# A change to a kernel

A Trainium2 kernel in raw Bass. Each change is traced through the code before it is run; then its result is given, and at the end why.

## The inputs

From the reference program:

~~~python
D_MODEL = 1024
BATCH = 1
SEQ = 256
DEPTH = 2
HEAD_DIM = 64
MEM_HEADS = 4
MEM_WIDTH = MEM_HEADS * HEAD_DIM
SB_HEADS = (D_MODEL - MEM_WIDTH) // (2 * HEAD_DIM)
MOBA_HEADS = SB_HEADS
SB_WIDTH = SB_HEADS * HEAD_DIM
MOBA_WIDTH = MOBA_HEADS * HEAD_DIM
MIX_WIDTH = SB_WIDTH + MOBA_WIDTH + MEM_WIDTH
IN_COLS = 4 * SB_WIDTH + 4 * MOBA_WIDTH + 2 * MEM_WIDTH
MEM_LEN = 256
SB_BLOCK = 128
MOBA_BLOCK = 256
MOBA_TOPK = 3
MOBA_Q_CHUNK = 64
ROPE_THETA = 500000.0
ROPE_DIMS = HEAD_DIM // 4
NORM_EPS = 1e-6
NEG_INF = -1e30
DEPTH_2 = 1
BLOCK = 128
N_META = 16
META_PAD = BLOCK - N_META
WINDOW = 128
ROPE_THETA_2 = 10000.0
RMS_EPS = 1e-6
NEG_INF_2 = -1e30
SWA_Q_HEADS = 16
SWA_KV_HEADS = 4
SWA_GROUP = SWA_Q_HEADS // SWA_KV_HEADS
SWA_WIDTH = SWA_Q_HEADS * HEAD_DIM
DIFF_HEADS = 8
DIFF_V_DIM = 2 * HEAD_DIM
DIFF_WIDTH = DIFF_HEADS * DIFF_V_DIM
D_FF = ((8 * D_MODEL // 3 + 255) // 256) * 256
QA_COLS = SWA_Q_HEADS * HEAD_DIM
KA_COLS = SWA_KV_HEADS * HEAD_DIM
def setup_inputs(seed=0):
    out = dict(first_inputs(seed))
    for name, value in second_inputs(seed + 1).items():
        if name != "x":
            out[name + "_2"] = value
    return out
def setup_inputs(seed=0):
    import zlib
    import numpy as np
    out = dict(_drawn_inputs(seed))
    spreads = {}
    factors = {'norm_g': 3.161,
     'mem_norm_g': 8.0,
     'attn_sink_2': 64.0,
     'diff_subln_gain_2': 3.383,
     'post_mix_gain_2': 3.394,
     'pre_ffn_gain_2': 3.45,
     'post_ffn_gain_2': 16.605}
    for name, (base, spread) in spreads.items():
        noise = np.random.default_rng([zlib.crc32(name.encode()), seed]).standard_normal(out[name].shape)
        drawn = base * np.exp(spread * noise) if base else spread * noise
        out[name] = __import__('jax').numpy.asarray(drawn.astype(out[name].dtype))
    for name, factor in factors.items():
        out[name] = (out[name] * factor).astype(out[name].dtype)
    return out
~~~

## The kernel

This version passes the check below. Parts that the changes do not touch are left out, as marked.

~~~python
import math
from contextlib import ExitStack
import numpy as np
import concourse.bass as bass
from concourse import mybir
F32 = mybir.dt.float32
F32R = mybir.dt.float32r
BF16 = mybir.dt.bfloat16
ACT = mybir.ActivationFunctionType
ALU = mybir.AluOpType
AX = mybir.AxisListType
P = 128
D = 1024
T = 256
NT = T // P
KC = D // P
DEPTH = 2
DH = 64
MEM_HEADS = 4
MEMW = MEM_HEADS * DH
SBW = (D - MEMW) // 2
ROPE1 = DH // 4
THETA1, THETA2 = 500000.0, 10000.0
EPS = 1e-6
NEG = -1e30
META = 16
KVH = 4
QA, KA, VA = 1024, 256, 256
QB = KB = VB = 1024
IN2 = QA + KA + VA + QB + KB + VB + 2 * D
DIFF_HEADS = 8
DFF = ((8 * D // 3 + 255) // 256) * 256
LAMBDA_INIT = 0.8 - 0.6 * math.exp(-0.3 * 0)
SCALE = DH ** -0.5
NSLOT = 5
NRAW = 4
UK = 2
NSTAGE = 3
NGAIN = 2
SMALL_BANK = 6
SMALL = 6
SPLIT_AHEAD = 3
SPLIT_LAST = ("diff", "mb", "wo", "bswa", "mkv")
C_ID, C_TRI, C_ONE = 0, 128, 256
# ... lines 45 to 48 left out
C_COSM = C_SIN2 + NT * DH
C_SINM = C_COSM + DH
C_END = C_SINM + DH
B_ID, B_SB, B_LOW, B_UP, B_END = 0, 128, 256, 384, 512
def constant_tables():
# ... lines 54 to 58 left out
    def angles(pos, theta, dims):
        inv = np.float32(theta) ** (-np.arange(dims // 2, dtype=np.float32) * np.float32(2.0)
                                    / np.float32(dims))
        a = pos.astype(np.float32)[:, None] * inv.astype(np.float32)[None, :]
        c, s = np.cos(a.astype(np.float64)), np.sin(a.astype(np.float64))
        return np.concatenate([c, c], 1), np.concatenate([-s, s], 1)
    for t in range(NT):
        c, s = angles(t * P + j, THETA1, ROPE1)
        f[:, C_COS1 + t * ROPE1:C_COS1 + (t + 1) * ROPE1] = c
        f[:, C_SIN1 + t * ROPE1:C_SIN1 + (t + 1) * ROPE1] = s
        c, s = angles(META + t * P + j, THETA2, DH)
        f[:, C_COS2 + t * DH:C_COS2 + (t + 1) * DH] = c
        f[:, C_SIN2 + t * DH:C_SIN2 + (t + 1) * DH] = s
    c, s = angles(np.arange(META), THETA2, DH)
    f[:META, C_COSM:C_COSM + DH] = c
    f[:META, C_SINM:C_SINM + DH] = s
    b = np.zeros((P, B_END), np.float32)
    b[:, B_ID:B_ID + P] = np.eye(P)
    r, c = j[:, None], j[None, :]
    b[:, B_SB:B_SB + P] = np.where(r < c, 0.0, NEG)
    b[:, B_LOW:B_LOW + P] = np.where(c <= r, 0.0, NEG)
    b[:, B_UP:B_UP + P] = np.where(r <= c, 0.0, NEG)
    return f, b
KINDS = {
    "sb": dict(n=512, q=0, k=128, v=256, g=384, heads=2, qw=128),
    "mb": dict(n=512, q=0, k=128, v=256, g=384, heads=2, qw=128),
    "mem": dict(n=512, q=0, g=256, heads=4, qw=256),
    "swa": dict(n=384, q=0, k=256, v=384, heads=4, qw=256),
    "diff": dict(n=384, q=0, k=128, v=256, heads=1, qw=128),
}
class Plan:
    def __init__(self):
        self.groups, self.steps, self.units = [], [], []
        self.bank_user = {}
        self.count = dict.fromkeys(("attn", "evac_act", "evac_dve", "jobs", "softs", "sbs", "outs", "batches",
                                    "his", "gated", "roped", "pts", "blends", "norms", "rstd", "norm_done",
                                    "groups", "silus", "turns"), 0)
    def next(self, name, n=1):
        self.count[name] += n
        return self.count[name]
    def group(self, kind, banks, units, **kw):
        g = dict(kind=kind, banks=banks, t_done=[], free=[], **kw)
        if kind in KINDS:
            g["ga"] = self.next("attn") - 1
            g["by"] = "evac_act"
        elif kind in ("mkv", "metakv"):
            g["by"] = "evac_act"
        else:
            g["by"] = None if kind in ("wo2", "fout") else "evac_dve"
        g["prev"] = [self.bank_user.get(b) for b in banks]
        for t, b in enumerate(banks):
            self.bank_user[b] = (g, t)
        g["units"] = [dict(loads=loads, operand=operand, chunks=chunks, g=g, first=(n == 0),
                           last=(n == len(units) - 1))
                      for n, (chunks, loads, operand) in enumerate(units)]
        self.groups.append(g)
        return g
SLOTS = {
    "sb": dict(turn_qk=(1,), gate=(1.25, 2.25), scores=(3, 3), later=(4, 4.5), out=(7.75, 7.5),
               turn_mix=(9,)),
    "mb": dict(turn_qk=(2.5,), gate=(2.25, 4.25), scores=(3, 4), turn_p=(4.5, 5), out=(5.5, 7),
               turn_mix=(7.5,)),
    "mem": dict(turn_qk=(1,), gate=(0.25, 2.25), scores=(1.75, 3.75, 3.75, 5.75), turn_p=(4, 6, 7, 7.75),
                out=(5.75, 6.75, 7.75, 8.75), turn_mix=(11.5,)),
    "swa": dict(turn_qk=(3.25, 2.75), scores=(4.75, 6.75, 6.75, 7.75), turn_p=(6.25, 7.25, 8.25, 9.25),
                out=(6.75, 8.25, 9.25, 10.5), turn_mix=(11.75,)),
    "diff": dict(turn_qk=(1.5, 2.5), scores=(4.25, 6), blend=(6.25,), turn_p=(7.75,), out=(8.75,),
                 turn_mix=(9.75,)),
}
def attention_slots(g):
    slots = {}
    jobs = [dict(g=g, a=a) for a in range(4)]
    for what, places in SLOTS[g["kind"]].items():
        for n, at in enumerate(places):
            if what == "turn_qk":
                s = dict(g=g, part=n)
            elif what == "gate":
                s = dict(g=g, t=n)
            elif what == "turn_mix":
                s = dict(g=g)
            else:
                s = jobs[n]
            slots.setdefault(at, []).append((what, s))
    return slots
def lay_out(timeline):
    due, steps = {}, []
    clock = 0.0
    order = []
    for what, arg in timeline:
        if what in ("unit", "unit_a") or (what == "unit_b" and arg["g"]["kind"] == "metakv"):
            order.append(arg)
    begun = ended = split = 0
    def splits(most=len(order)):
        nonlocal split
        while split < most and split < begun + SPLIT_AHEAD and split < ended + NSLOT:
            steps.append(("split", order[split]))
            split += 1
    def part(name, u):
        nonlocal clock, begun, ended
        g = u["g"]
        tile = 0 if name == "unit" or g["kind"] == "metakv" else 1
        if tile == 0:
            assert order[begun] is u
            begun += 1
        steps.append((name, u))
        if name == "unit_end":
            assert order[ended] is u
            ended += 1
        if g["kind"] not in SPLIT_LAST:
            splits()
        if u["last"] and (g["by"] or g["kind"] == "gates"):
            steps.append(("evac", dict(g=g, t=tile)))
            if g["kind"] in ("mb", "swa", "diff") and tile == 1:
                steps.append(("rope", dict(g=g)))
        if u["last"] and g["kind"] in KINDS and name == "unit_end":
            for at, some in attention_slots(g).items():
                due.setdefault(clock + 0.5 + at, []).extend(some)
        clock += 0.5
        for k in sorted(k for k in due if k <= clock):
# ... lines 178 to 180 left out
    for what, arg in timeline:
# ... lines 182 to 195 left out
        else:
            steps.append((what, arg))
    assert not due and begun == ended == split == len(order)
    return steps
def number(pl, steps):
    slot_dmas = [0] * NRAW
# ... lines 202 to 209 left out
    last_mem = None
    km_ready = 0
    other_ready = {}
    gate_before = {}
    product_done = {}
    def ring(s, free, of=""):
        n = len(ring_free)
        s[of + "bank"] = SMALL_BANK + n % 2
        s[of + "bank_free"] = ring_free[n - 2] if n >= 2 else None
        ring_free.append(free)
    for what, s in steps:
        g = s.get("g") if isinstance(s, dict) else None
        if what in ("unit", "unit_end"):
# ... lines 223 to 225 left out
            if what == "unit_end":
                s["ended"] = True
            if s["last"]:
                if tile or g["kind"] == "metakv":
# ... lines 230 to 256 left out
        elif what == "rope_meta":
            s["roped"] = pl.next("roped")
            s["ready"] = meta_kv_ready
        elif what == "gate":
            s["n"] = pl.next("gated") - 1
            s["before"] = gate_before.get(s["t"])
            gate_before[s["t"]] = s["n"] + 1
        elif what == "scores":
            s["j"] = j = pl.next("jobs") - 1
            s["p_free"] = probs_reader.get(j % 4)
            s["meta_out"] = meta_turned.get(j % 2)
            if g["kind"] == "sb":
                s["sb"] = pl.next("sbs") - 1
            else:
                s["soft"] = pl.next("softs") - 1
            if g["kind"] == "mem":
                g["km_ready"] = km_ready
            g["last_scores"] = j + 1
        elif what == "turn_qk":
            s["batch"] = pl.next("batches") - 1
            s["turned"] = pl.next("turns")
            ring(s, ("turned", s["turned"]))
            g["qk_ready"] = s["turned"]
        elif what == "turn_mk":
            s["batch"] = pl.next("batches") - 1
            s["turned"] = pl.next("turns")
            ring(s, ("turned", s["turned"]))
            km_ready = s["turned"]
            s["mem_before"] = last_mem
        elif what == "blend":
            s["blended"] = pl.next("blends")
            probs_reader[(s["j"] + 1) % 4] = ("blended", s["blended"])
        elif what == "turn_p":
            s["batch"] = pl.next("batches") - 1
            s["pt"] = pl.next("pts") - 1
            ring(s, ("pt_ready", s["pt"] + 1))
            s["pt_free"] = outs_of_pt[s["pt"] - 2] if s["pt"] >= 2 else None
            probs_reader[s["j"] % 4] = ("tp_done", s["batch"] + 1)
            if g["kind"] in ("swa", "diff"):
                meta_turned[s["j"] % 2] = s["pt"] + 1
        elif what == "out":
            s["o"] = pl.next("outs") - 1
            ring(s, ("out_used", s["o"] + 1), "out_")
            if g["kind"] == "mem":
                last_mem = g
            s["first_out"] = "last_out" not in g
# ... lines 303 to 307 left out
        elif what in ("norm", "addnorm", "metanorm"):
# ... lines 309 to 316 left out
            else:
                s["ready"] = (mem_ready if N["source"] == "mem" else x_ready)[t]
            s["rstd"] = pl.next("rstd")
            s["done"] = pl.next("norm_done")
# ... lines 321 to 328 left out
        if what in ("turn_norm", "turn_meta", "turn_f", "turn_mix"):
# ... lines 330 to 347 left out
def make_plan(W):
    pl = Plan()
    line = []
    def cols(w, rows, *ranges):
        return (w, rows, ranges)
    def add(gi):
        line.extend(("unit", u) for u in gi["units"])
    def units_of(loads_of, operand):
        return [((c, c + UK), loads_of(c), operand) for c in range(0, KC, UK)]
    def norm(what="norm", **kw):
        N = dict(**kw)
        return [(what, dict(norm=N, t=t)) for t in range(1 if what == "metanorm" else NT)]
    def norm_turns(source, dest, t):
        return [("turn_norm", dict(source=source, dest=dest, t=t, c=c)) for c in range(0, KC, 4)]
    def tile_by_tile(units, between=()):
        line.extend(("unit_a", u) for u in units)
        line.extend(between)
        line.extend(("unit_b", u) for u in units)
    w1 = [W["w_in"][layer] for layer in range(DEPTH)]
    pairs = 0
    def banks():
        nonlocal pairs
        pairs += 1
        return (0, 1) if pairs % 2 else (2, 3)
    def memory_norm():
        return (norm(source="mem", dest="mem_n"),
                [turn for t in range(NT) for turn in norm_turns("mem_n", "m", t)])
    def memory_keys(layer, extra):
        g = pl.group("mkv", banks(), units_of(
            lambda c: [(0, 1, W["w_mem_kv"][layer], c, 0, 0, 2 * MEMW)], "m"), layer=layer)
        side(g, extra)
        return ("turn_mk", dict(mkv=g))
    def side(gi, extra):
        for n, u in enumerate(gi["units"]):
            line.append(("unit", u))
            line.extend(extra.get(n, []))
    def head_group(layer, kind, p):
        base = {"sb": 0, "mb": 4 * SBW, "mem": 8 * SBW}[kind]
        if kind == "mem":
            def loads(c):
                return [(0, 1, w1[layer], c, base, 0, 512)]
            mix = [("mix", 6), ("mix", 7)]
        else:
            def loads(c):
                return [(0, 4, w1[layer], c, base + p * P, SBW, P)]
            mix = [("mix", {"sb": 0, "mb": 3}[kind] + p)]
        return pl.group(kind, banks(), units_of(loads, "h"), layer=layer, pair=p, mix=mix)
    def meta_group(n):
        c0 = ([QA] + [QA + KA + VA + QB + k * 512 for k in range(4)])[n]
        return pl.group("metakv", (n % 4,), units_of(lambda c: [(0, 1, W["w_in_2"], c, c0, 0, 512)],
                                                     "m"), n=n)
# ... lines 399 to 458 left out
        def loads(c, kv=kv):
            return [(0, 1, w2, c, kv * 256, 0, 256), (256, 2, w2, c, QA + kv * DH, KA, DH)]
# ... lines 461 to 463 left out
        def loads(c, d=d):
            return [(0, 3, w2, c, QA + KA + VA + d * P, QB, P)]
# ... lines 466 to 492 left out
        def loads(c, j=j):
            return [(0, 2, W["w_ffn_in_2"], c, j * 256, DFF, 256)]
        fin.append((j, units_of(loads, "h")))
    fo = [pl.group("fout", (n, 2 + n), [], n=n) for n in range(2)]
    def outs_of(j):
        return [dict(loads=[(0, 1, W["w_ffn_out_2"], 2 * j, n * 512, 0, 512)],
                     operand="f", chunks=(2 * j, 2 * j + UK), g=fo[n],
                     first=(j == 0), last=(j == nf - 1)) for n in range(2)]
# ... lines 501 to 528 left out
def build(nc, A, out):
    W = dict(w_in=[A["w_in"][i] for i in range(DEPTH)], w_mem_kv=[A["w_mem_kv"][i] for i in range(DEPTH)],
# ... lines 531 to 534 left out
    U, STEPS = pl.units, pl.steps
# ... lines 536 to 539 left out
    with ctx:
        def sb(name, shape, dt=F32):
            return ctx.enter_context(nc.sbuf_tensor(name, shape, dt))
        def sem(name):
            return ctx.enter_context(nc.semaphore(name))
        psum = ctx.enter_context(nc.psum_tensor("psum", [P, 8, 512], F32))
        cf = sb("cf", [P, C_END])
        cb = sb("cb", [P, B_END], BF16)
# ... lines 548 to 561 left out
        km_t = sb("km_t", [P, 2, T])
        sgate = sb("sgate", [P, 2, NT, 256])
        gtmp = sb("gtmp", [P, NT, 256])
        qk = sb("qk", [P, 2, 784])
# ... lines 566 to 588 left out
        SRC = {"x": x, "xn": xn, "mem": mem_v, "mem_n": mem_n}
# ... lines 590 to 608 left out
        turned = sem("turned")
        pt_ready = sem("pt_ready")
        turned_hi = sem("turned_hi")
        tp_done = sem("tp_done")
        scores_done = sem("scores_done")
        negmax = sem("negmax")
        probs_ready = sem("probs_ready")
# ... lines 616 to 631 left out
        dve_order = sem("dve_order")
# ... lines 633 to 635 left out
        SEM = dict(s_x0=s_x[0], s_x1=s_x[1], s_small=s_small, s_meta=s_meta,
# ... lines 637 to 640 left out
        def wait(eng, what):
            if what is not None:
                eng.wait_ge(SEM[what[0]], what[1])
        def rows(w, c):
            return w[c * P:(c + UK) * P, :].rearrange("(k p) n -> p k n", p=P)
# ... lines 646 to 653 left out
        for i, (what, s) in enumerate(STEPS):
# ... lines 655 to 684 left out
        def load_gain(eng, n):
            src, slot = gain_loads[n]
            if n >= NGAIN:
                eng.wait_ge(*gain_freed[n - NGAIN])
            eng.dma_start(gain[:, slot, :], src.partition_broadcast(P).rearrange("p a n -> p (a n)"))\
               .then_inc(s_gain[slot] if n else s_gain_first, 16)
        def bank_free(eng, g, t):
            prev = g["prev"][t]
            if prev is not None and prev[0]["by"]:
                eng.wait_ge(SEM[prev[0]["by"]], prev[0]["free"][prev[1]])
# ... lines 695 to 741 left out
        def _(pool):
            pool.wait_ge(s_x[1], 16)
            load_gain(pool, 1)
            pool.dma_start(mem_v, A["mem"][0].rearrange("(t p) d -> p t d", p=P)).then_inc(s_mem, 16)
            pool.dma_start(sinks[:, 0:16], A["attn_sink_2"].partition_broadcast(P)
                           .rearrange("p a n -> p (a n)")).then_inc(s_small, 16)
# ... lines 748 to 753 left out
            def link(ins):
                order[0] += 1
                ins.then_inc(pool_order, 1)
                pool.wait_ge(pool_order, order[0])
            pool.wait_ge(s_const, 32)
            memory_norms = 0
            for i, (what, s) in enumerate(STEPS):
                if what == "norm" and s["norm"]["source"] == "mem" and s["t"] == NT - 1:
                    memory_norms += 1
                    if memory_norms == DEPTH:
# ... lines 764 to 767 left out
                if what == "rope_meta":
                    pool.wait_ge(evac_act, s["ready"])
                    cm, smn = cf[0:META, C_COSM:C_COSM + DH], cf[0:META, C_SINM:C_SINM + DH]
                    half = DH // 2
                    n = s["n"]
                    for k0 in [0] if n == 0 else [META_KB + k * 4 * DH for k in (2 * n - 2, 2 * n - 1)]:
                        vm = meta_kv[:, k0:k0 + 4 * DH].rearrange("p (h d) -> p h d", d=DH)
                        am = rtmp[0:META, 0, 0:4 * DH].rearrange("p (h d) -> p h d", d=DH)
                        bm = rtmp[0:META, 1, 0:4 * DH].rearrange("p (h d) -> p h d", d=DH)
                        nc.gpsimd.tensor_tensor(am, vm, cm.unsqueeze(1).to_broadcast([META, 4, DH]), ALU.mult)
                        nc.gpsimd.tensor_tensor(bm[:, :, 0:half], vm[:, :, half:DH],
                                                smn[:, 0:half].unsqueeze(1).to_broadcast([META, 4, half]),
                                                ALU.mult)
                        link(nc.gpsimd.tensor_tensor(bm[:, :, half:DH], vm[:, :, 0:half],
                                                     smn[:, half:DH].unsqueeze(1).to_broadcast([META, 4, half]),
                                                     ALU.mult))
                        last = nc.gpsimd.tensor_tensor(vm, am, bm, ALU.add)
# ... lines 785 to 795 left out
                g = s["g"]
                st = stage[:, g["ga"] % NSTAGE]
                if g["kind"] == "mb":
                    v = st[:, :, 0:256].rearrange("p t (h d) -> p t h d", d=DH)
                    nh, w, half = 4, ROPE1, ROPE1 // 2
                    cos, sin = C_COS1, C_SIN1
                else:
                    nh = 5 if g["kind"] == "swa" else 4
                    v = st[:, :, 0:nh * DH].rearrange("p t (h d) -> p t h d", d=DH)
                    w, half = DH, DH // 2
# ... lines 806 to 810 left out
                for t in range(NT):
# ... lines 812 to 821 left out
                    if t < NT - 1:
                        link(last)
                if g["kind"] == "swa":
                    link(last)
                    last = nc.gpsimd.tensor_copy(st[:, :, 320:384], st[:, :, 256:320])
# ... lines 827 to 829 left out
        def _(pe):
            pe.wait_ge(s_ident, 16)
            def turn(pairs):
                for o, i, n in pairs:
                    last = nc.tensor.transpose(o, i, cf[0:n, C_ID:C_ID + n])
                last.then_inc(tp_done, 1)
            where = {}
            for i, (what, s) in enumerate(STEPS):
                if what in ("unit", "unit_end"):
# ... lines 839 to 842 left out
                    name, n = u["operand"], u["width"]
                    pe.wait_ge(turned, max(where[(name, c % KC, t)] for c in range(*u["chunks"])))
                    if u["first"]:
                        bank_free(pe, g, t)
                    bank = g["banks"][t]
                    for kk in range(UK):
                        c = (u["chunks"][0] + kk) % KC
                        for z, (sx, wx) in enumerate(((S_hi, w_hi), (S_lo, w_hi), (S_hi, w_lo))):
                            last = nc.tensor.matmul(
                                psum[:, bank, 0:n], sx[name][:, c, t * P:(t + 1) * P], wx[:, u["slot"], kk, 0:n],
                                start=u["first"] and kk == 0 and z == 0, stop=u["last"] and kk == UK - 1 and z == 2,
                                skip_group_check=True)
                    if what == "unit_end":
                        last.then_inc(unit_used, 1)
                    elif u["last"]:
                        last.then_inc(group_done, 1)
                elif what in ("turn_norm", "turn_meta"):
# ... lines 860 to 863 left out
                    if what == "turn_norm":
                        src = SRC[s["source"]]
                        turn([(psum[:, bank, k * P:(k + 1) * P],
                                  src[:, s["t"], (s["c"] + k) * P:(s["c"] + k + 1) * P], P) for k in range(4)])
                        for k in range(4):
                            where[(s["dest"], s["c"] + k, s["t"])] = s["turned"]
                    else:
                        turn([(psum[:, bank, k * META:(k + 1) * META],
                                  meta_n[:, (s["c"] + k) * P:(s["c"] + k + 1) * P], META) for k in range(4)])
                        for k in range(4):
                            where[("m", s["c"] + k, 0)] = s["turned"]
                elif what == "turn_f":
                    b = s["batch"]
                    wait(pe, s["bank_free"])
                    pe.wait_ge(evac_dve, s["f"]["free"][-1])
                    bank = s["bank"]
                    turn([(psum[:, bank, (c * NT + t) * P:(c * NT + t + 1) * P],
                              o_st[:, s["j"] % 2, t, c * P:(c + 1) * P], P)
                             for c in range(2) for t in range(NT)])
                    for c in range(2):
                        for t in range(NT):
                            where[("f", (2 * s["j"] + c) % KC, t)] = s["turned"]
                elif what == "turn_qk":
                    g = s["g"]
                    K = KINDS[g["kind"]]
                    st = stage[:, g["ga"] % NSTAGE]
                    if "roped" in g:
                        pe.wait_ge(roped, g["roped"])
                    pe.wait_ge(evac_act, g["free"][-1])
                    wait(pe, s["bank_free"])
                    bank = s["bank"]
                    if s["part"] == 0:
                        tiles = [(t, K["q"] + c * P) for c in range(K["qw"] // P) for t in range(NT)]
                        if g["kind"] in ("sb", "mb"):
                            tiles += [(t, K["k"]) for t in range(NT)]
                        turn([(psum[:, bank, n * P:(n + 1) * P], st[:, t, c0:c0 + P], P)
                              for n, (t, c0) in enumerate(tiles)])
                    else:
                        pe.wait_ge(roped, meta_roped)
                        k0 = META_K2 + g["kv"] * P if g["kind"] == "swa" else META_KB + g["d"] * P
                        turn([(psum[:, bank, t * P:(t + 1) * P], st[:, t, K["k"]:K["k"] + P], P)
                              for t in range(NT)]
                             + [(psum[:, bank, T:T + META], meta_kv[:, k0:k0 + P], META)])
                elif what == "turn_mk":
                    pe.wait_ge(evac_act, s["mkv"]["free"][-1])
                    wait(pe, s["bank_free"])
                    turn([(psum[:, s["bank"], (c * NT + t) * P:(c * NT + t + 1) * P],
                           mkv[:, t, c * P:(c + 1) * P], P) for c in range(2) for t in range(NT)])
                elif what == "scores":
                    g = s["g"]
                    kind, j, a = g["kind"], s["j"], s["a"]
                    pe.wait_ge(turned, g["qk_ready"])
                    if j >= 2:
                        pe.wait_ge(probs_ready, j - 1)
                    if s["meta_out"]:
                        pe.wait_ge(pt_ready, s["meta_out"])
                    lo = 64 * (a % 2)
                    buf = qk[lo:lo + 64, g["ga"] % 2]
                    qoff = (a // 2) * T if kind in ("swa", "mem") else 0
                    koff = 2 * P * (KINDS[kind]["qw"] // P)
                    def mm(o, l, r, start, stop=True):
                        return nc.tensor.matmul(o, l, r, start=start, stop=stop, skip_group_check=True)
                    idb = cb[:, B_ID:B_ID + P]
                    if kind == "sb":
                        S = psum[:, 4 + j % 2]
                        mm(S[:, 0:T], buf[:, koff:koff + P], buf[:, 0:T], True, False)
                        mm(S[:, T:T + P], buf[:, koff + P:koff + T], buf[:, P:T], False, False)
                        mm(S[:, 0:P], idb, cb[:, B_SB:B_SB + P], False, False)
                        last = mm(S[:, T:T + P], idb, cb[:, B_SB:B_SB + P], False, True)
                    elif kind == "mb":
                        S = psum[:, 4 + j % 2]
                        mm(S[:, 0:P], buf[:, 0:P], buf[:, koff:koff + P], True, False)
                        mm(S[:, T:2 * T], buf[:, P:T], buf[:, koff:koff + T], False, False)
                        mm(S[:, 0:P], idb, cb[:, B_LOW:B_LOW + P], False, False)
                        last = mm(S[:, T + P:2 * T], idb, cb[:, B_LOW:B_LOW + P], False, True)
                    elif kind == "mem":
                        pe.wait_ge(turned, g["km_ready"])
                        S = psum[:, 4 + j % 2]
                        keys = km_t[lo:lo + 64, a // 2, :]
                        mm(S[:, 0:T], buf[:, qoff:qoff + P], keys, True, False)
                        last = mm(S[:, T:2 * T], buf[:, qoff + P:qoff + T], keys, False, True)
                    else:
                        for t in range(NT):
                            S = psum[:, 2 + 2 * (j % 2) + t]
                            q = buf[:, qoff + t * P:qoff + (t + 1) * P]
                            last = mm(S[:, 0:T + META], q, buf[:, koff:koff + T + META], True, kind == "diff")
                            if kind == "swa":
                                m = B_LOW if t == 0 else B_UP
                                at = P if t == 0 else 0
                                last = mm(S[:, at:at + P], idb, cb[:, m:m + P], False, True)
                    last.then_inc(scores_done, 1)
                elif what == "later":
                    j = s["j"]
                    pe.wait_ge(sb_soft, s["sb"] + 1)
                    S = psum[:, 4 + j % 2]
                    r = sbt[:, j % 2]
                    nc.tensor.matmul(S[:, 0:384], cf[:, C_TRI:C_TRI + P], r[:, 0:384], start=False, stop=False,
                                     skip_group_check=True)
                    nc.tensor.matmul(S[:, P:T], cf[:, C_ONE:C_ONE + P], r[:, T:384], start=False, stop=True,
                                     skip_group_check=True).then_inc(sb_sum, 1)
                elif what == "turn_p":
                    g = s["g"]
                    kind, j, b = g["kind"], s["j"], s["batch"]
                    wait(pe, s["bank_free"])
                    if kind == "diff":
                        pe.wait_ge(blended, s["blended"])
                    else:
                        pe.wait_ge(probs_ready, j + 1)
                    pr = probs[:, j % 4]
                    blocks = [(0, 0), (1, 0), (1, 1)] if kind == "mb" else [(0, 0), (0, 1), (1, 0), (1, 1)]
                    todo = [(psum[:, s["bank"], n * P:(n + 1) * P], pr[:, t, k * P:(k + 1) * P], P)
                            for n, (t, k) in enumerate(blocks)]
                    if kind in ("swa", "diff"):
                        todo += [(psum[0:META, 2 + 2 * (j % 2) + t, 384:512], pr[:, t, T:T + META], P)
                                 for t in range(NT)]
                    turn(todo)
                elif what == "out":
                    g = s["g"]
                    kind, j, o = g["kind"], s["j"], s["o"]
                    vs = stage[:, g["ga"] % NSTAGE]
                    wide = P if kind == "diff" else DH
                    if kind == "mem":
                        vs, v0 = mkv, MEMW + s["a"] * DH
                    else:
                        v0 = KINDS[kind]["v"] + (s["a"] * DH if kind in ("sb", "mb") else 0)
                    if kind == "swa":
                        vm = meta_kv[:, META_VA + g["kv"] * DH:META_VA + (g["kv"] + 1) * DH]
                    elif kind == "diff":
                        vm = meta_kv[:, META_VB + g["d"] * P:META_VB + (g["d"] + 1) * P]
                    if kind == "sb":
                        pe.wait_ge(probs_ready, j + 1)
                        src = probs[:, j % 4].rearrange("p t k -> p (t k)")
                        blocks = [[(0, 0)], [(1, 0), (2, 1)]]
                    else:
                        pe.wait_ge(pt_ready, s["pt"] + 1)
                        src = p_t[:, s["pt"] % 2]
                        blocks = [[(0, 0)], [(1, 0), (2, 1)]] if kind == "mb" \
                            else [[(0, 0), (1, 1)], [(2, 0), (3, 1)]]
                    wait(pe, s["out_bank_free"])
                    for t in range(NT):
                        dst = psum[:, s["out_bank"], t * wide:(t + 1) * wide]
                        for n, (blk, kt) in enumerate(blocks[t]):
                            end = n == len(blocks[t]) - 1 and kind not in ("swa", "diff")
                            last = nc.tensor.matmul(dst, src[:, blk * P:(blk + 1) * P], vs[:, kt, v0:v0 + wide],
                                                    start=(n == 0), stop=end)
                        if kind in ("swa", "diff"):
                            last = nc.tensor.matmul(dst, p_tm[:, s["pt"] % 2, t * P:(t + 1) * P], vm,
                                                    start=False, stop=True)
                    last.then_inc(out_done, 1)
                elif what == "turn_mix":
                    g = s["g"]
                    b = s["batch"]
                    wait(pe, s["bank_free"])
                    pe.wait_ge(out_used, g["last_out"])
                    turn([(psum[:, s["bank"], (c * NT + t) * P:(c * NT + t + 1) * P],
                              o_st[:, g["ga"] % 2, t, c * P:(c + 1) * P], P)
                             for c in range(len(g["mix"])) for t in range(NT)])
                    for name, c in g["mix"]:
                        for t in range(NT):
                            where[(name, c, t)] = s["turned"]
                elif what == "small":
                    pe.wait_ge(const_done, 1)
                elif what == "settle":
                    pe.wait_ge(probs_ready, pl.count["jobs"])
        @block.scalar
        def _(act):
            order = [0]
            def link(ins):
                order[0] += 1
                ins.then_inc(act_order, 1)
                act.wait_ge(act_order, order[0])
            def split(u):
                act.wait_ge(w_landed[u["raw"]], u["landed"])
                if u["u"] >= NSLOT:
                    act.wait_ge(unit_used, u["u"] - NSLOT + 1)
                n = u["width"]
                nc.scalar.activation(w_hi[:, u["slot"], :, 0:n], raw[:, u["raw"], :, 0:n], ACT.Copy)\
                    .then_inc(hi_ready, 1)
            nc.scalar.preload_act_table_set("natural_log_exp_and_others")
            act.wait_ge(eps_set, 1)
            for i, (what, s) in enumerate(STEPS):
                if what == "split":
                    split(s)
                elif what in ("norm", "addnorm", "metanorm"):
                    N, t = s["norm"], s["t"]
                    wait(act, s["ready"])
                    if what == "norm":
                        srct = SRC[N["source"]][:, t, :]
                        junk = (xn if N["source"] != "mem" else mem_n)[:, t, :]
                    elif what == "metanorm":
                        srct, junk = meta_v, meta_n
                    else:
                        srct, junk = psum[:, 2 * t:2 * t + 2, :].rearrange("p b n -> p (b n)"), xn[:, t, :]
                    rowsn = META if what == "metanorm" else P
                    c = 4 * (N["n"] % 4) + 2 * t
                    ss = nstat[0:rowsn, c:c + 1]
# ... lines 1060 to 1062 left out
                    nc.scalar.activation(rs, ss, ACT.Exp, scale=-0.5).then_inc(rstd_ready, 1)
                elif what in ("turn_norm", "turn_meta", "turn_f", "turn_mix"):
                    b = s["batch"]
                    act.wait_ge(tp_done, b + 1)
# ... lines 1067 to 1069 left out
                elif what == "evac":
# ... lines 1071 to 1075 left out
                    if kind in KINDS:
                        K = KINDS[kind]
                        st = stage[:, g["ga"] % NSTAGE]
                        if g["ga"] >= NSTAGE and t == 0:
                            act.wait_ge(out_done, by_ga[g["ga"] - NSTAGE]["last_out"])
                        nc.scalar.activation(st[:, t, 0:K["qw"]], ps[:, 0:K["qw"]], ACT.Copy, scale=SCALE)
                        if kind == "swa":
                            last = nc.scalar.activation(
                                st[:, t, 256:512].rearrange("p (i n) -> p i n", i=2)[:, :, 0:DH],
# ... lines 1085 to 1092 left out
                    elif kind == "metakv":
                        nc.scalar.activation(meta_kv[:, g["n"] * 512:(g["n"] + 1) * 512], ps[0:META, :], ACT.Copy)\
                            .then_inc(evac_act, 1)
                    elif kind == "ffn":
# ... lines 1097 to 1105 left out
                elif what == "small":
                    act.wait_ge(lam_sums, 1)
                    nc.scalar.activation(lam[:, 2:4], lam[:, 0:2], ACT.Exp).then_inc(lam_exp, 1)
                elif what == "gate":
                    g, t = s["g"], s["t"]
                    c0, gw = KINDS[g["kind"]]["g"], KINDS[g["kind"]]["qw"]
                    act.wait_ge(evac_act, g["free"][t])
                    if s["before"]:
                        act.wait_ge(gate_done, s["before"])
                    nc.scalar.activation(gtmp[:, t, 0:gw], stage[:, g["ga"] % NSTAGE, t, c0:c0 + gw], ACT.Exp,
                                         scale=-1.0).then_inc(gate_e, 1)
                elif what == "scores":
# ... lines 1118 to 1120 left out
                    if kind == "sb":
                        S = psum[:, 4 + j % 2, 0:384]
                        pr = probs[:, j % 4].rearrange("p t k -> p (t k)")[:, 0:384]
                        act.wait_ge(scores_done, j + 1)
                        link(nc.scalar.activation(pr, S, ACT.Abs))
                        link(nc.scalar.activation(pr, pr, ACT.Exp, scale=-1.0))
                        nc.scalar.activation(pr, pr, ACT.Ln, bias=1.0).then_inc(sb_log, 1)
                    else:
                        act.wait_ge(negmax, s["soft"] + 1)
                        stt = stats[:, j % 4]
                        for t in range(NT):
                            if kind in ("mb", "mem"):
                                n = P if (kind == "mb" and t == 0) else T
                                src = psum[:, 4 + j % 2, t * T:t * T + n]
                            else:
                                n = T + META
                                src = psum[:, 2 + 2 * (j % 2) + t, 0:n]
                            last = nc.scalar.activation(probs[:, j % 4, t, 0:n], src, ACT.Exp,
                                                        bias=stt[:, t:t + 1], accum_out=stt[:, 2 + t:3 + t])
                        if kind == "swa":
                            last = nc.scalar.activation(stt[:, 6:8], stt[:, 4:6], ACT.Exp)
                        last.then_inc(probs_ready, 1)
                elif what == "later":
                    j = s["j"]
                    act.wait_ge(sb_sum, s["sb"] + 1)
                    pr = probs[:, j % 4].rearrange("p t k -> p (t k)")[:, 0:384]
                    nc.scalar.activation(pr, psum[:, 4 + j % 2, 0:384], ACT.Exp).then_inc(probs_ready, 1)
                elif what == "turn_p":
                    kind = s["g"]["kind"]
# ... lines 1150 to 1154 left out
                    if kind in ("swa", "diff"):
                        b0 = 2 + 2 * (s["j"] % 2)
                        last = nc.scalar.activation(p_tm[:, s["pt"] % 2, :].rearrange("p (t q) -> p t q", t=NT),
                                                    psum[0:META, b0:b0 + 2, 384:512], ACT.Copy)
                    last.then_inc(pt_ready, 1)
                elif what == "out" and s["g"]["kind"] == "diff":
                    act.wait_ge(out_done, s["o"] + 1)
# ... lines 1162 to 1172 left out
        def _(dve):
            order = [0]
            def link(ins):
                order[0] += 1
                ins.then_inc(dve_order, 1)
                dve.wait_ge(dve_order, order[0])
            def split(u):
                dve.wait_ge(w_landed[u["raw"]], u["landed"])
                dve.wait_ge(hi_ready, u["u"] + 1)
                if u["u"] >= NSLOT:
                    dve.wait_ge(unit_used, u["u"] - NSLOT + 1)
                n = u["width"]
                nc.vector.tensor_tensor(w_lo[:, u["slot"], :, 0:n], raw[:, u["raw"], :, 0:n],
                                        w_hi[:, u["slot"], :, 0:n].bitcast(F32), ALU.subtract)\
                    .then_inc(lo_ready, 1)
            nc.vector.memset(eps_col[:], EPS).then_inc(eps_set, 1)
            for i, (what, s) in enumerate(STEPS):
                if what == "split":
                    split(s)
                elif what == "masks":
                    dve.wait_ge(s_const, 32)
                    nc.vector.tensor_copy(cb[:], mask_in).then_inc(const_done, 1)
                elif what == "small":
                    dve.wait_ge(s_small, 16 * SMALL)
# ... lines 1197 to 1226 left out
                elif what in ("turn_norm", "turn_meta", "turn_f", "turn_mix"):
                    b = s["batch"]
                    dve.wait_ge(turned_hi, s["hi"])
                    dst, src = turn_aps(what, s)
                    nc.vector.tensor_tensor(dst[1], src, dst[0].bitcast(F32), ALU.subtract).then_inc(turned, 1)
                elif what == "turn_qk":
                    g = s["g"]
                    if g["ga"] >= 2:
                        dve.wait_ge(scores_done, by_ga[g["ga"] - 2]["last_scores"])
                    q_n = NT * P * (KINDS[g["kind"]]["qw"] // P)
                    two = g["kind"] in ("swa", "diff", "mem")
                    dve.wait_ge(tp_done, s["batch"] + 1)
                    n0 = q_n if two else q_n + T
                    if s["part"] == 0:
                        nc.vector.tensor_copy(qk[:, g["ga"] % 2, 0:n0], psum[:, s["bank"], 0:n0]).then_inc(turned, 1)
                    else:
                        nc.vector.tensor_copy(qk[:, g["ga"] % 2, q_n:q_n + T + META],
                                              psum[:, s["bank"], 0:T + META]).then_inc(turned, 1)
                elif what == "turn_mk":
                    if s["mem_before"]:
                        dve.wait_ge(scores_done, s["mem_before"]["last_scores"])
                    dve.wait_ge(tp_done, s["batch"] + 1)
                    nc.vector.tensor_copy(km_t[:].rearrange("p c k -> p (c k)"), psum[:, s["bank"], :])\
                        .then_inc(turned, 1)
                elif what == "gate":
                    g, t = s["g"], s["t"]
# ... lines 1253 to 1257 left out
                    nc.vector.tensor_tensor(sgate[:, g["ga"] % 2, t, 0:gw], gt,
                                            stage[:, g["ga"] % NSTAGE, t, c0:c0 + gw],
                                            ALU.mult).then_inc(gate_done, 1)
                    dve.wait_ge(gate_done, s["n"] + 1)
                elif what == "scores":
# ... lines 1263 to 1265 left out
                    if kind == "sb":
# ... lines 1267 to 1273 left out
                        continue
                    dve.wait_ge(scores_done, j + 1)
                    if j >= 4:
                        dve.wait_ge(probs_ready, j - 3)
                    if kind == "mb":
                        nc.vector.tensor_reduce(stt[:, 0:1], psum[:, 4 + j % 2, 0:P], AX.X, ALU.max, negate=True)
# ... lines 1280 to 1297 left out
                elif what == "blend":
                    j0 = s["j"]
                    j1 = j0 + 1
                    dve.wait_ge(probs_ready, j1 + 1)
                    nc.vector.reciprocal(rec[:, j0 % 4, 0:2], stats[:, j0 % 4, 2:4])
                    link(nc.vector.reciprocal(rec[:, j1 % 4, 0:2], stats[:, j1 % 4, 2:4]))
# ... lines 1304 to 1313 left out
                elif what == "out":
# ... lines 1315 to 1317 left out
                    if s["first_out"] and g["ga"] >= 2:
                        dve.wait_ge(tp_done, by_ga[g["ga"] - 2]["mixed"])
                    if kind in ("mb", "mem", "swa"):
                        dve.wait_ge(probs_ready, j + 1)
                        if kind == "swa":
                            link(nc.vector.tensor_tensor(stats[:, j % 4, 2:4], stats[:, j % 4, 2:4],
# ... lines 1324 to 1391 left out
_INS = ["x", "mem", "norm_g", "w_in", "mem_norm_g", "w_mem_kv", "w_out", "final_norm_g", "meta_tokens_2",
# ... lines 1393 to 1395 left out
def kernel(**inputs):
# ... lines 1397 to 1402 left out
    for name in _INS:
        a = _np.ascontiguousarray(inputs[name])
        arrays[f"in_{name}"] = a
        args[name] = nc.dram_tensor(f"in_{name}", a.shape, _mybir.dt.from_np(a.dtype), kind="ExternalInput").ap()
    out = nc.dram_tensor("out", (1, T, D), F32, kind="ExternalOutput").ap()
# ... lines 1408 to 1411 left out
~~~

## The check

Each version is built for the chip and then run in the instruction-level simulator with its race detector on. The run must end, and the outputs must be finite and agree with the reference within bounds. A version can fail by a data race, a semaphore race, a deadlock, NaN or inf, wrong values, a read of memory that it has not written, or a refusal by the build. The simulator fills memory that was never written with NaN and refuses most reads of bytes that still belong to an earlier tile.

## Change 1, to the kernel above

~~~diff
--- before.py
+++ after.py
@@ -116,18 +116,20 @@
 SLOTS = {
     "sb": dict(turn_qk=(1,), gate=(1.25, 2.25), scores=(3, 3), later=(4, 4.5), out=(7.75, 7.5),
                turn_mix=(9,)),
-    "mb": dict(turn_qk=(2.5,), gate=(2.25, 4.25), scores=(3, 4), turn_p=(4.5, 5), out=(5.5, 7),
+    "mb": dict(turn_qk=(2.5,), gate=(2.25, 4.25), scores=(3, 3), turn_p=(4.5, 5), out=(5.5, 7),
                turn_mix=(7.5,)),
-    "mem": dict(turn_qk=(1,), gate=(0.25, 2.25), scores=(1.75, 3.75, 3.75, 5.75), turn_p=(4, 6, 7, 7.75),
+    "mem": dict(turn_qk=(1,), gate=(0.25, 2.25), scores=(1.75, 1.75, 4.25, 4.25), turn_p=(4, 5.25, 6.5, 7.5),
                 out=(5.75, 6.75, 7.75, 8.75), turn_mix=(11.5,)),
-    "swa": dict(turn_qk=(3.25, 2.75), scores=(4.75, 6.75, 6.75, 7.75), turn_p=(6.25, 7.25, 8.25, 9.25),
+    "swa": dict(turn_qk=(3.25, 2.75), scores=(4.75, 4.75, 7, 7), turn_p=(6.25, 7.25, 8.25, 9.25),
                 out=(6.75, 8.25, 9.25, 10.5), turn_mix=(11.75,)),
-    "diff": dict(turn_qk=(1.5, 2.5), scores=(4.25, 6), blend=(6.25,), turn_p=(7.75,), out=(8.75,),
+    "diff": dict(turn_qk=(1.5, 2.5), scores=(4.25, 4.25), blend=(6.25,), turn_p=(7.75,), out=(8.75,),
                  turn_mix=(9.75,)),
 }
 def attention_slots(g):
     slots = {}
     jobs = [dict(g=g, a=a) for a in range(4)]
+    for a in (0, 2):
+        jobs[a]["mate"] = jobs[a + 1]
     for what, places in SLOTS[g["kind"]].items():
         for n, at in enumerate(places):
             if what == "turn_qk":
@@ -909,49 +911,71 @@
                     wait(pe, s["bank_free"])
                     turn([(psum[:, s["bank"], (c * NT + t) * P:(c * NT + t + 1) * P],
                            mkv[:, t, c * P:(c + 1) * P], P) for c in range(2) for t in range(NT)])
-                elif what == "scores":
+                elif what == "scores" and "mate" in s:
                     g = s["g"]
-                    kind, j, a = g["kind"], s["j"], s["a"]
+                    kind = g["kind"]
+                    pair = (s, s["mate"])
+                    assert s["mate"]["j"] == s["j"] + 1
                     pe.wait_ge(turned, g["qk_ready"])
-                    if j >= 2:
-                        pe.wait_ge(probs_ready, j - 1)
-                    if s["meta_out"]:
-                        pe.wait_ge(pt_ready, s["meta_out"])
-                    lo = 64 * (a % 2)
-                    buf = qk[lo:lo + 64, g["ga"] % 2]
-                    qoff = (a // 2) * T if kind in ("swa", "mem") else 0
+                    if s["j"] >= 1:
+                        pe.wait_ge(probs_ready, s["j"])
+                    for h in pair:
+                        if h["meta_out"]:
+                            pe.wait_ge(pt_ready, h["meta_out"])
+                    if kind == "mem":
+                        pe.wait_ge(turned, g["km_ready"])
                     koff = 2 * P * (KINDS[kind]["qw"] // P)
                     def mm(o, l, r, start, stop=True):
                         return nc.tensor.matmul(o, l, r, start=start, stop=stop, skip_group_check=True)
                     idb = cb[:, B_ID:B_ID + P]
+                    def query(h):
+                        lo = 64 * (h["a"] % 2)
+                        qoff = (h["a"] // 2) * T if kind in ("swa", "mem") else 0
+                        return qk[lo:lo + 64, g["ga"] % 2, qoff:qoff + T]
+                    def key(h):
+                        lo = 64 * (h["a"] % 2)
+                        if kind == "mem":
+                            return km_t[lo:lo + 64, h["a"] // 2, :]
+                        return qk[lo:lo + 64, g["ga"] % 2, koff:koff + (T + META if kind in ("swa", "diff") else T)]
                     if kind == "sb":
-                        S = psum[:, 4 + j % 2]
-                        mm(S[:, 0:T], buf[:, koff:koff + P], buf[:, 0:T], True, False)
-                        mm(S[:, T:T + P], buf[:, koff + P:koff + T], buf[:, P:T], False, False)
-                        mm(S[:, 0:P], idb, cb[:, B_SB:B_SB + P], False, False)
-                        last = mm(S[:, T:T + P], idb, cb[:, B_SB:B_SB + P], False, True)
+                        for h in pair:
+                            mm(psum[:, 4 + h["j"] % 2, 0:T], key(h)[:, 0:P], query(h), True, False)
+                        for h in pair:
+                            mm(psum[:, 4 + h["j"] % 2, T:T + P], key(h)[:, P:T], query(h)[:, P:T], False, False)
+                        for h in pair:
+                            S = psum[:, 4 + h["j"] % 2]
+                            mm(S[:, 0:P], idb, cb[:, B_SB:B_SB + P], False, False)
+                            mm(S[:, T:T + P], idb, cb[:, B_SB:B_SB + P], False, True).then_inc(scores_done, 1)
                     elif kind == "mb":
-                        S = psum[:, 4 + j % 2]
-                        mm(S[:, 0:P], buf[:, 0:P], buf[:, koff:koff + P], True, False)
-                        mm(S[:, T:2 * T], buf[:, P:T], buf[:, koff:koff + T], False, False)
-                        mm(S[:, 0:P], idb, cb[:, B_LOW:B_LOW + P], False, False)
-                        last = mm(S[:, T + P:2 * T], idb, cb[:, B_LOW:B_LOW + P], False, True)
+                        for h in pair:
+                            mm(psum[:, 4 + h["j"] % 2, 0:P], query(h)[:, 0:P], key(h)[:, 0:P], True, False)
+                        for h in pair:
+                            mm(psum[:, 4 + h["j"] % 2, T:2 * T], query(h)[:, P:T], key(h), False, False)
+                        for h in pair:
+                            S = psum[:, 4 + h["j"] % 2]
+                            mm(S[:, 0:P], idb, cb[:, B_LOW:B_LOW + P], False, False)
+                            mm(S[:, T + P:2 * T], idb, cb[:, B_LOW:B_LOW + P], False, True).then_inc(scores_done, 1)
                     elif kind == "mem":
-                        pe.wait_ge(turned, g["km_ready"])
-                        S = psum[:, 4 + j % 2]
-                        keys = km_t[lo:lo + 64, a // 2, :]
-                        mm(S[:, 0:T], buf[:, qoff:qoff + P], keys, True, False)
-                        last = mm(S[:, T:2 * T], buf[:, qoff + P:qoff + T], keys, False, True)
+                        for h in pair:
+                            mm(psum[:, 4 + h["j"] % 2, 0:T], query(h)[:, 0:P], key(h), True, False)
+                        for h in pair:
+                            mm(psum[:, 4 + h["j"] % 2, T:2 * T], query(h)[:, P:T], key(h), False, True)\
+                                .then_inc(scores_done, 1)
                     else:
                         for t in range(NT):
-                            S = psum[:, 2 + 2 * (j % 2) + t]
-                            q = buf[:, qoff + t * P:qoff + (t + 1) * P]
-                            last = mm(S[:, 0:T + META], q, buf[:, koff:koff + T + META], True, kind == "diff")
-                            if kind == "swa":
-                                m = B_LOW if t == 0 else B_UP
-                                at = P if t == 0 else 0
-                                last = mm(S[:, at:at + P], idb, cb[:, m:m + P], False, True)
-                    last.then_inc(scores_done, 1)
+                            for h in pair:
+                                last = mm(psum[:, 2 + 2 * (h["j"] % 2) + t, 0:T + META],
+                                          query(h)[:, t * P:(t + 1) * P], key(h), True, kind == "diff")
+                                if kind == "diff" and t == NT - 1:
+                                    last.then_inc(scores_done, 1)
+                        if kind == "swa":
+                            for h in pair:
+                                for t in range(NT):
+                                    m = B_LOW if t == 0 else B_UP
+                                    at = P if t == 0 else 0
+                                    last = mm(psum[:, 2 + 2 * (h["j"] % 2) + t, at:at + P], idb, cb[:, m:m + P],
+                                              False, True)
+                                last.then_inc(scores_done, 1)
                 elif what == "later":
                     j = s["j"]
                     pe.wait_ge(sb_soft, s["sb"] + 1)
~~~

### Trace

1. The hunks, in order.
 - `SLOTS`: both scores of a pair get one time. mb (3,3), mem (1.75,1.75,4.25,4.25), swa (4.75,4.75,7,7), diff (4.25,4.25). mem `turn_p` moves to (4,5.25,6.5,7.5); swa and diff `turn_p` stay.
 - `attention_slots`: jobs 0 and 2 get `"mate"` pointing at jobs 1 and 3.
 - PE `scores`: runs only where `"mate" in s` and issues both jobs. It touches PSUM banks 4 + j%2, or 2 + 2*(j%2) + t, the semaphores `probs_ready`, `pt_ready`, `turned` and `scores_done`, and operands from `qk`, `km_t`, `cb`.

2. Are mates numbered consecutively? `attention_slots` appends both to the same list, in order, and `setdefault(...).extend(some)` keeps them adjacent. The sort is over keys. `number` counts jobs in step order, so the mate gets j+1. The assert holds. In sb, mb and diff, jobs 2 and 3 are never numbered, but they are never placed either.

3. Is the bank wait strong enough? Old: job j waited `probs_ready >= j-1`. New: a pair (j, j+1) waits `probs_ready >= j`, so jobs 0..j-1 are finished. Pair (2,3) waits for 2, so jobs 0 and 1 are through and their score reads are done. A middle pair (20,21) waits for 20. This covers both parities.

4. Can that wait hang? A group has 4 units, each two halves of 0.5, so successive ends are 4 apart. With one group ending at clock E, sb `later` falls at E+4 and E+4.5; the earliest next scores are those of mem at E+4+1.75 = E+5.75. swa's second pair is at E+7, and the next pair is at E+8.25 (diff) or E+8.75 (swa). Every awaited increment comes from an earlier step. Both mates are issued before the DVE and ACT branches need them, and those branches still run for each job. No cycle appears.

5. `scores_done` counts. sb: one increment per h after its two mask products. mb: the same. mem: on the second product. diff: at t = 1 per h. swa: after both masks per h. Each job gives exactly one, in j order. The Trainium skill says matmuls complete in program order, so `scores_done >= j+1` means job j is complete.

6. Products and operands. For a=0, `lo` is 0; for a=1, 64; for a=2, `qoff` is T. `key` for swa/diff is koff..koff+272 and for sb/mb koff..koff+256, the same columns as before. sb uses key 0:P against all of query and key P:T against query P:T, as before. The start flag is set once per bank. The mates use different banks, so one mate's start cannot clear the other's bits. Two row tiles of 64 rows write different banks at any adjacent pair, and the full-height mask products come after. The values agree with the old code.

7. mem at E: job 0 is turned at 4 and job 1 at 5.25; the next two-head group writes the slots of these two jobs at E+7. sb followed by mem: mem's second pair is at E+8.25, after sb outs at 7.75 and 7.5. swa then swa: jobs 4,5 at 8.75 against turns at 6.25 and 7.25. Each reader is numbered first. For mem's `p_t`, the turn of pt2 at 6.5 follows the out at 5.75, and pt3 at 7.5 follows 6.75. The assignment of `outs_of_pt` is among omitted lines, but the order is the favourable one.

8. Meta transposes. `turn_p` for swa/diff also writes `psum[0:META, 2 + 2 * (j % 2) + t, 384:512]`, inside the score banks of job j. `meta_out` takes `meta_turned.get(j % 2)`, which exists only if that `turn_p` was numbered before the scores. Old swa order: scores 0 at 4.75, turn 0 at 6.25, scores 1 and 2 at 6.75, turn 1 at 7.25, scores 3 at 7.75. Turn j always preceded scores j+2.
 New order: scores 0,1 at 4.75; turn 0 at 6.25; scores 2,3 at 7; turn 1 at 7.25. Does turn 1 now follow the scores that share its banks? Jobs before swa come in pairs and fours, so local job 1 is odd: its banks are 4 and 5, and job 3 also uses 4 and 5. Yes, it follows. Job 3's `meta_out` can only name an older turn.

9. Bytes at stake. Scores of job 3 lie in columns 0:272, the transposes in 384:512, so no byte is overwritten, and turn 1 reads its probs from SBUF. Values alone would survive. But the Trainium skill says that a TensorE write together with a VectorE or ScalarE read in one bank and quadrant is a collision even at disjoint columns, and that guarding must go by bank × quadrant. Partitions 0:16 are in quadrant 0, which the readers of all 128 partitions include.

10. Is there any order between PE's turn 1 and the readers of job 3? DVE waits `scores_done` for job 3 and then forms the negated maximum, whose swa lines are omitted; the ACT reader is printed: `activation(probs..., src, ACT.Exp, ...)` with `src = psum[:, 2 + 2 * (j % 2) + t, 0:n]`, banks 4 and 5. It ends with the increment that makes `probs_ready` 4 (locally). PE's turn 1 waits `probs_ready >= j + 1` = 2, met before scores 2,3 were even issued. Its other wait is `bank_free`, the ring user two back. Near 6.75 the ring holds out 0 (`out_used`) and, with a following swa, its `turn_qk` part (`turned`); both are signalled by steps before 7. One half unit lies on PE between 7 and 7.25; its splits are laid out ahead, and nothing printed in it waits for job 3's probs. So PE can write banks 4 and 5 while ACT is in `Exp` on them.

11. Other instances. swa then swa: scores of jobs 4,5 at E+8.75, turn of job 3 at E+9.25, again banks 4 and 5. Last swa then diff: diff scores at E+8.25 against 9.25, the same. diff then diff: turn at 7.75, next scores at 8.25, in the safe order. Reuse of columns 384:512 between turns 1 and 3 is ordered, because scores 5 at 8.75 waits turn 1's `pt_ready`.

12. Weighing. The pairing arithmetic, counts, operands and liveness hold. What breaks is the old invariant that job j's meta transposes precede scores j+2: swa's turn 1 now writes banks 4 and 5 with no wait against job 3's readers. The forecast is an unordered bank conflict in the first swa group. The remaining doubt is whether the checker orders PSUM accesses by bank or only by bytes, since the columns are disjoint.

Verdict before the run: it fails with a data race (chance of passing: 30 in 100).

### Result

The version failed with a data race.

~~~text
PsumBankConflict: PSUM bank conflict (core 0): DVE READ(psum) and the earlier PE WRITE(psum) both use PSUM bank 4, partitions 0-31, and nothing orders them: the earlier instruction is PE instruction #1753 and engine DVE is only synchronized with PE instructions through #1742.
Prior Instruction I-3746 :  PE Matmult out=[dt.float32@psum_set+2432:[[4096, 16], [1, 128]]] in=[dt.float32@cf_set:[[832, 128], [1, 128]], dt.float32@probs_set+800:[[2176, 128], [1, 16]]] start_tensor_calc=True stop_tensor_calc=True is_transpose=True tile_size=(128, 32) tile_position=(0, 0) 
Current Instruction I-10291 : DVE TensorReduce wait:S[probs_ready]>=32 out=[dt.float32@stats_set+24:[[32, 128], [1, 2]]] in=[dt.float32@psum_set+2048:[[4096, 128], [512, 2], [1, 272]]] op=AluOpType.max axis=AxisListType.X negate=True  update:S[dve_order]++1
~~~

## Trying a fix

Steps 8 to 11 found it. `probs_set+800` is slot 1: PE #1753 is job 33's meta transpose into bank 4. `probs_ready>=32` marks DVE's reduction of job 35. The turn must wait for every issued job, which also covers the next group's pair.

~~~diff
--- before.py
+++ after.py
@@ -297,4 +297,5 @@
             if g["kind"] in ("swa", "diff"):
                 meta_turned[s["j"] % 2] = s["pt"] + 1
+                s["issued"] = pl.count["jobs"]
         elif what == "out":
             s["o"] = pl.next("outs") - 1
@@ -993,5 +994,5 @@
                         pe.wait_ge(blended, s["blended"])
                     else:
-                        pe.wait_ge(probs_ready, j + 1)
+                        pe.wait_ge(probs_ready, s["issued"] if kind == "swa" else j + 1)
                     pr = probs[:, j % 4]
                     blocks = [(0, 0), (1, 0), (1, 1)] if kind == "mb" else [(0, 0), (0, 1), (1, 0), (1, 1)]
~~~

Each swa `turn_p` now follows the `Exp` of every job issued before it, hence DVE's reduction behind `negmax`. Jobs 34 and 35, and a following swa or diff pair, signal `probs_ready` from steps before the turn, so no cycle is expected; sb jobs, which signal later, lie outside. Diff turns keep `blended`, which suffices in their order. Omitted lines and later hazards that the stop hid remain the risk. Chance of passing: 88 in 100.

The patched version passed the check.

The run confirms that `issued` orders the turns after the readers, including those of a following swa or diff pair issued before the turn; the patched version was not run on a chip. It cures the fault, but "must wait for every issued job" is too wide: only the latest job on the same banks matters, so the turns of jobs 0 and 2 wait for one job too many. The turns of jobs 1 and 3 give up overlap with the newer pair's softmax. All pairings stay.

## Why change 1 failed

The rule comes from the Trainium skill's page on PSUM and from the message: accesses of two engines must be ordered by bank and quadrant, even at disjoint columns. Before the change each turn preceded the next scores in its banks, and PE's program order with `scores_done` protected the readers. A chip would be harmed if the accesses overlap: the page reports status 1004 and mostly wrong data for colliding readers.

The trace in hindsight. The forecast of the trace was right. Steps 8 to 10 decided it. Step 10 stressed ACT's `Exp` as reader; the message names the DVE maximum, whose swa lines are left out and which step 10 mentioned only in passing. Step 9 is false for a chip in "Values alone would survive": the skill page says that colliding reads mostly return wrong data, disjoint columns included. The result settles the doubt of step 12: the checker goes by bank and quadrant, since it names partitions 0-31 for a write to 16 partitions. Step 11's later instances, a turn at 9.25 after scores at 8.75 or 8.25, were not reported, because the run stopped at the first; in the patched version those turns wait for the newer pair.

To carry over. When jobs that alternate between PSUM banks are issued earlier in pairs, check each other PE write into those banks, such as a transpose parked in spare columns: it must still precede the next scores there, or wait for their readers.
